# A change to a kernel

A Trainium2 kernel in raw Bass. Each change is traced through the code before it is run; then its result is given, and at the end why.

## The inputs

From the reference program:

~~~python
D_MODEL = 1024
BATCH = 1
SEQ = 256
DEPTH = 1
N_HEADS = 8
HEAD_DIM = 64
ATTN_WIDTH = N_HEADS * HEAD_DIM
ROPE_THETA = 10000.0
MOBA_BLOCK = 256
MOBA_TOPK = 3
Q_CHUNK = 64
SSM_GROUP_SIZE = 16
SSM_GROUPS = 32
SSM_WIDTH = SSM_GROUPS * SSM_GROUP_SIZE
SSM_STATE = 64
DT_MIN = 0.001
DT_MAX = 0.1
IN_WIDTH = SSM_WIDTH + 3 * ATTN_WIDTH + 2 * D_MODEL
N_EXPERTS = 32
TOP_K = 4
D_FF = D_MODEL
SWIGLU_ALPHA = 1.702
SWIGLU_LIMIT = 7.0
MOE_BLOCK = 128
NORM_EPS = 1e-6
NEG_INF = -1e30
DEPTH_2 = 2
NEG_INF_2 = -1e30
TINY = 1e-30
D_FF_2 = 2816
Q_BLOCK = 128
MLA_HEADS = 8
MLA_NOPE = 64
MLA_ROPE = 32
MLA_V = 64
MLA_Q_LORA = 256
MLA_KV_LORA = 128
GLA_HEADS = 4
GLA_DK = 64
GLA_DV = 128
GLA_GATE_RANK = 16
GLA_GATE_TAU = 16.0
GLA_CHUNK = 64
NSA_HEADS = 16
NSA_KV_GROUPS = 4
NSA_HEAD_DIM = 64
NSA_CMP_LEN = 32
NSA_CMP_STRIDE = 16
NSA_CMP_HIDDEN = 128
NSA_SEL_LEN = 64
NSA_TOP_N = 16
NSA_WINDOW = 512
NSA_Q_BLOCK = 64
NSA_FORCE_SCORE = 1e4
HY_IN = sum(HY_SPLITS)
def setup_inputs(seed=0):
    out = dict(first_inputs(seed))
    for name, value in second_inputs(seed + 1).items():
        if name != "x":
            out[name + "_2"] = value
    return out
def setup_inputs(seed=0):
    import zlib
    import numpy as np
    out = dict(_drawn_inputs(seed))
    spreads = {}
    factors = {'ffn_post_g': 3.179,
     'ssm_lam_re': 200.0,
     'b_gate': 8.0,
     'b_up': 8.0,
     'b_down': 8.0,
     'ffn_norm_2': 3.745,
     'mix_norm_2': 3.271,
     'mla_q_norm_2': 8.0,
     'mla_kv_norm_2': 8.0,
     'gla_b_a_2': 3.35,
     'gla_out_norm_2': 7.688,
     'nsa_pos_k_2': 21.42,
     'final_norm_2': 22.846,
     'nsa_pos_v_2': 23.142,
     'ssm_c_re': 4.657}
    for name, (base, spread) in spreads.items():
        noise = np.random.default_rng([zlib.crc32(name.encode()), seed]).standard_normal(out[name].shape)
        drawn = base * np.exp(spread * noise) if base else spread * noise
        out[name] = jnp.asarray(drawn.astype(out[name].dtype))
    for name, factor in factors.items():
        out[name] = (out[name] * factor).astype(out[name].dtype)
    return out
~~~

## The kernel

This version passes the check below. Parts that the changes do not touch are left out, as marked.

~~~python
from contextlib import ExitStack
import numpy as np
import concourse.bass as bass
from concourse import mybir
F32 = mybir.dt.float32
F32R = mybir.dt.float32r
BF16 = mybir.dt.bfloat16
I32 = mybir.dt.int32
ALU = mybir.AluOpType
ACT = mybir.ActivationFunctionType
AX_X = mybir.AxisListType.X
P = 128
S = 256
TT = S // P
D = 1024
KT = D // P
# ... lines 17 to 19 left out
E = 32
# ... lines 21 to 26 left out
STEP_WIDTH = 2 * STEP_GATE + STEP_TILES * D
# ... lines 28 to 30 left out
MOE_PIECE = 4096
MOE_PIECES = 6
MOE_RING = 8
# ... lines 34 to 90 left out
SIGNALS = """small_loaded step_dve step_act step_pool phase_end
# ... lines 92 to 98 left out
 router_pe router_dve router_exp y_init y_kept tie_loaded bias_loaded
# ... lines 100 to 106 left out
ROUTER_PE = {n: i + 1 for i, n in enumerate(["folded 0", "folded 1", "router_ready", "places_ready 1", "places_ready 2", "order_sum", "weights_T", "sorted_sum"])}
ROUTER_DVE = {n: i + 1 for i, n in enumerate(["folded_read 0", "folded_read 1", "chosen", "router_in", "keys_ready", "order_ready", "weights_ready", "flag_ready", "weights_T_done", "sorted_done"])}
# ... lines 109 to 120 left out
        self.src, self.width, self.slot, self.free, self.landed = src, width, slot, free, landed
class Part:
    def __init__(self, src, lo, width, slot, at, free, sem, landed):
        self.src, self.lo, self.width, self.slot, self.at, self.free, self.sem, self.landed = src, lo, width, slot, at, free, sem, landed
# ... lines 125 to 128 left out
def plan_ring(sig):
# ... lines 130 to 133 left out
    def item(name, src, width, done, slot=None):
# ... lines 135 to 140 left out
        order.append(plan[name])
# ... lines 142 to 152 left out
    def part(name, src, lo, width, slot, sub, done):
        count[slot, sub] += 16
        plan[name] = Part(src, lo, width, slot, 2048 * sub, held[slot, sub], sems[slot, sub], count[slot, sub])
        order.append(plan[name])
# ... lines 157 to 176 left out
    before = list(order)
# ... lines 178 to 193 left out
    for at, j in enumerate(NSA_ORDER):
# ... lines 195 to 229 left out
def ada_tensor(k, pe, j):
# ... lines 231 to 235 left out
    for kk, kt in enumerate(ADA_PARTS[part]):
# ... lines 237 to 294 left out
def ada_wide_scalar(k, act, i):
# ... lines 296 to 298 left out
    at = (2 + 2 * g) * D + c * 512
# ... lines 300 to 352 left out
def token_scale_vector(k, dve, i, squared=False):
    s, vs = k["sig"], k["vs"]
    dve.wait_ge(s["sumsq"], 2 * i + 2)
    dve.tensor_scalar(k["ss"][:, 2:4], k["ss"][:, 0:2], 1.0 / D, EPS, ALU.mult, ALU.add).then_inc(s["meansq"], 1)
# ... lines 357 to 413 left out
def norm_rows_vector(k, dve, i):
# ... lines 415 to 417 left out
    dve.tensor_scalar(k["ss"][:, 2:4], k["ss"][:, 0:2], 1.0 / D, EPS, ALU.mult, ALU.add).then_inc(s["meansq"], 1)
# ... lines 419 to 450 left out
def project_tensor(k, pe, names, base, ncols, src, kts, start, part=None, banks=(0, 1, 2, 3), norm=None):
    s = k["sig"]
    steps = list(part or range(2 * kts * len(names)))
    if norm is not None:
        steps[:2 * KT] = [t * KT + kt for half in range(2) for t in range(TT) for kt in range(half * KT // 2, (half + 1) * KT // 2)]
    for at, m in enumerate(steps):
# ... lines 457 to 473 left out
def project_read(k, eng, t, base, dsts, part=None, banks=(0, 1, 2, 3), norm=None):
    s = k["sig"]
    for j in part or range(len(dsts)):
# ... lines 477 to 486 left out
        elif norm is not None:
# ... lines 488 to 617 left out
def angles_of(k, q):
    if q == 1:
        scratch = k["rows"][:, 0:2 * D]
    elif q == 3:
# ... lines 622 to 678 left out
def ssm_tensor(k, pe):
# ... lines 680 to 691 left out
    def outputs(q):
# ... lines 693 to 698 left out
        for n_, (c, trig, part) in enumerate(((0, 0, 0), (1, 1, 1), (2, 0, 1), (2, 1, 0))):
# ... lines 700 to 761 left out
def turn_tensor(k, pe, jobs, base):
    s = k["sig"]
    for j, pieces in enumerate(jobs):
# ... lines 765 to 767 left out
        for src, n, col in pieces:
# ... lines 769 to 771 left out
def turn_read(k, eng, jobs, base, parity):
    s = k["sig"]
    for j, (dst, n, cols, *gain) in enumerate(jobs):
# ... lines 775 to 778 left out
        src = k["ps"][b % 4][0:n, 0:cols]
        if parity == 0:
            eng.activation(dst, src, ACT.Copy, scale=gain[0] if gain else 1.0).then_inc(s["heads_T_act"], 1)
        elif gain:
# ... lines 783 to 785 left out
def turn_one(k, pe, pieces, bank):
    for src, n, col in pieces:
# ... lines 788 to 790 left out
def turned_copy(k, eng, scalar, job, bank, ready):
    s = k["sig"]
    dst, n, cols, *gain = job
    src = k["ps"][bank][0:n, 0:cols]
    eng.wait_ge(s["heads_T"], ready)
    if scalar:
        eng.activation(dst, src, ACT.Copy, scale=gain[0] if gain else 1.0).then_inc(s["heads_T_act"], 1)
    elif gain:
# ... lines 799 to 804 left out
def attend_batches(batches, first_batch, first_pair):
    pair = first_pair
    for n, u in enumerate(batches):
# ... lines 808 to 811 left out
def attend_tensor(k, pe, batches, out_free=None, between=None):
# ... lines 813 to 830 left out
    def weigh(u):
# ... lines 832 to 834 left out
        elif u.first and out_free is not None:
# ... lines 836 to 850 left out
    for n, u in enumerate(batches):
# ... lines 852 to 857 left out
def attend_vector(k, dve, batches, scale):
# ... lines 859 to 868 left out
    def normalise(u):
# ... lines 870 to 878 left out
        for side in range(2):
            for t, (lo, hi) in enumerate(((0, P), (P, 3 * P))):
# ... lines 881 to 885 left out
    for n, u in enumerate(batches):
# ... lines 887 to 889 left out
def attend_scalar(k, act, batches, scale):
    s = k["sig"]
    def exps(u):
# ... lines 893 to 896 left out
        for side in range(2):
            for t, (lo, hi) in enumerate(((0, P), (P, 3 * P))):
# ... lines 899 to 909 left out
    for n, u in enumerate(batches):
# ... lines 911 to 916 left out
def moba_batches(k):
    out = []
    for h in range(0, HEADS, 2):
        out.append(Batch(
# ... lines 921 to 925 left out
def mla_batches(k):
    out = []
    for h in range(0, MLA_H, 2):
        out.append(Batch(
# ... lines 930 to 934 left out
def nsa_batches(k):
    out = []
    for h in range(0, NSA_H, 2):
        g, at = h // (NSA_H // NSA_G), 3 * h
        for br, (kT, v) in enumerate(((k["ksT"], k["nkv"]), (k["kwT"], k["nwv"]))):
            quad = 32 * (h // 2 % 4)
            out.append(Batch(
# ... lines 942 to 983 left out
        dve.tensor_tensor(k["catT"][:, u, :], m[:, 0:S], m[:, S:2 * S], ALU.add).then_inc(s["merged"], 1)
def out_tensor(k, pe, names, src, nxt=None):
    s = k["sig"]
    for u, (t, half) in enumerate(quarters(True)):
# ... lines 988 to 1007 left out
def post_norm_vector(k, dve, src, done, base, row):
    s, vs = k["sig"], k["vs"]
    def gained(u):
        half, t = divmod(u, 2)
        dve.wait_ge(done, u + 1)
        g = k["rows"][:, row * D + half * 512:row * D + (half + 1) * 512]
# ... lines 1014 to 1019 left out
    dve.tensor_scalar(k["ss"][:, 2:4], k["ss"][:, 0:2], 1.0 / D, EPS, ALU.mult, ALU.add).then_inc(s["post_mean"], 1)
# ... lines 1021 to 1034 left out
def moe_norm_vector(k, dve):
    s, vs = k["sig"], k["vs"]
    g = k["rows"][:, 5 * D:6 * D]
# ... lines 1038 to 1040 left out
    dve.tensor_scalar(k["ss"][:, 2:4], k["ss"][:, 0:2], 1.0 / D, EPS, ALU.mult, ALU.add).then_inc(s["post_mean"], 1)
# ... lines 1042 to 1059 left out
class Sweep:
# ... lines 1061 to 1066 left out
    def turned(self, w, late=False):
        return [e for e in self.events if e.turn_at == w and (e.v == w) == late]
    def downs(self, w, late=False):
        return [e for e in self.events if e.down_at == w and (self.pair_ends(w) and e.ends) == late]
# ... lines 1071 to 1078 left out
def moe_plan():
    units, events, plan = [], [], []
    for a in range(MOE_SWEEPS):
        new, done = len(units), len(events)
        for p, kind in enumerate(MOE_KINDS):
            spans = MOE_SPANS[kind]
            group = [Unit(len(units) + j, p, at, width) for j, (at, width) in enumerate(spans[a] if a < len(spans) else ())]
# ... lines 1086 to 1088 left out
            for u, i in order:
                e = Event(len(events), u, i)
                u.first, u.last = e.v if e.begins else u.first, e.v
                events.append(e)
# ... lines 1093 to 1096 left out
        plan.append(Sweep(units[new:], events[done:]))
    return plan
MOE_PLAN = moe_plan()
def moe_stream():
    out, last = [], {}
    for a, plan in enumerate(MOE_PLAN):
        for w in plan.slots:
            use = [(e, j) for e in plan.events if e.v == w for parts in e.gate_parts for j in parts]
            use += [(e, j) for e in plan.events if e.down_at == w for j in e.down_parts]
            for e, j in use:
                piece = (a, e.unit.p, j)
                if piece not in last:
                    out.append(piece)
# ... lines 1110 to 1112 left out
MOE_STREAM, MOE_LAST = moe_stream()
MOE_AHEAD = (0, 1, 2, 3, 5)
assert all(MOE_STREAM[n][:2] == (0, 0) for n in MOE_AHEAD)
MOE_PLACE = {piece: n for n, piece in enumerate(MOE_STREAM)}
def moe_piece(k, pe, sweep, p, j):
    n = MOE_PLACE[sweep, p, j]
    pe.wait_ge(k["moe_landed"][n % MOE_RING], 16 * (n // MOE_RING + 1))
    return k["pieces"][n % MOE_RING]
# ... lines 1121 to 1161 left out
def router_stats_vector(k, dve):
# ... lines 1163 to 1173 left out
    dve.tensor_scalar(k["ss"][:, 2:4], k["ss"][:, 0:2], 1.0 / D, EPS, ALU.mult, ALU.add).then_inc(s["meansq"], 1)
# ... lines 1175 to 1179 left out
def token_rows_vector(k, dve, t, part):
    s, vs = k["sig"], k["vs"]
    xn = k["xn"][:, t, :]
    if part == 0:
        vs.mark(dve.scalar_tensor_tensor(out=xn, in0=k["x"][:, t, :], scalar=k["ss"][:, 4 + t:5 + t], in1=k["rows"][:, 4 * D:5 * D], op0=ALU.mult, op1=ALU.mult))
    else:
        vs.wait()
        dve.tensor_tensor(xn, xn, k["rows"][:, 3 * D:4 * D], ALU.add).then_inc(s["xn_ready"], 1)
# ... lines 1188 to 1225 left out
def sort_tensor(k, pe):
    s = k["sig"]
    pe.wait_ge(s["router_dve"], ROUTER_DVE["weights_ready"])
    for kind, rows in enumerate((k["place"], k["wtok"])):
# ... lines 1230 to 1237 left out
def bias_tensor(k, pe):
    s = k["sig"]
    pe.wait_ge(s["tie_loaded"], 16)
    for t in range(TT):
        for half in range(2):
            mm = pe.matmul(k["ps"][6 - 4 * t + half][:, :], k["wT"][0:E, 1, t * P:(t + 1) * P], k["b_down"][0:E, half * 512:(half + 1) * 512], start=True, stop=True)
        mm.then_inc(s["y_init"], 1)
# ... lines 1245 to 1285 left out
        vs.mark(dve.scalar_tensor_tensor(out=k["place"][:, t, :], in0=k["ps"][5][:, t * E:(t + 1) * E], scalar=1.0, in1=k["chosen"][:, t, :], op0=ALU.add, op1=ALU.mult))
# ... lines 1287 to 1289 left out
    vs.mark(dve.tensor_scalar(k["place"][:, :, :], k["place"][:, :, :], 1.0, None, ALU.subtract))
# ... lines 1291 to 1313 left out
def bias_split_vector(k, dve):
    s, vs = k["sig"], k["vs"]
    lo, hi = slice(E, 2 * E), slice(2 * E, 3 * E)
    dve.wait_ge(s["bias_loaded"], 48)
    b, r, parts = k["b_gu"], k["b_rest"], k["b_parts"]
    vs.mark(dve.tensor_copy(parts[0:3 * E, :], b[0:3 * E, :]))
    vs.wait()
    vs.mark(dve.tensor_tensor(r[0:3 * E, :], b[0:3 * E, :], parts[0:3 * E, :], ALU.subtract))
    vs.wait()
    vs.mark(dve.tensor_copy(parts[hi, :], r[hi, :]))
    vs.mark(dve.tensor_copy(parts[lo, :], r[lo, :]))
    vs.wait()
    vs.mark(dve.tensor_tensor(r[hi, :], r[hi, :], parts[hi, :], ALU.subtract))
    vs.wait()
    dve.tensor_copy(parts[hi, :], r[hi, :]).then_inc(s["moe_bias"], 1)
def bias_vector(k, dve):
    s = k["sig"]
    dve.wait_ge(s["y_init"], 1)
    for half in range(2):
        dve.tensor_copy(k["total"][:, 0, half * 512:(half + 1) * 512], k["ps"][6 + half][:, :]).then_inc(s["y_kept"], 1)
def bias_scalar(k, act):
    s = k["sig"]
    act.wait_ge(s["y_init"], 2)
# ... lines 1337 to 1381 left out
def moe_tensor(k, pe, sweep):
# ... lines 1383 to 1392 left out
    def gate_up(e, between):
# ... lines 1394 to 1397 left out
        x = k["xeT"][:, q % 2, :, at:at + n]
# ... lines 1399 to 1402 left out
        for kh in range(2):
            w = {j // 2: moe_piece(k, pe, sweep, u.p, j) for j in e.gate_parts[kh]}
            for kk in range(4):
                kt = 4 * kh + kk
                for c, (i, h) in enumerate(tiles):
# ... lines 1408 to 1413 left out
        for c, (i, h) in enumerate(tiles):
# ... lines 1415 to 1423 left out
    def down(e):
# ... lines 1425 to 1433 left out
        for f in range(4):
            h, j = divmod(f, 2)
            for c, piece in enumerate(w):
                lo = j * P + (32 * (2 * c + h) if u.light else MOE_SLOTS * h)
                hid = k["moe_hT"][v % 4][:, lo:lo + u.width]
                for half in range(2):
                    at = f * D + half * 512
# ... lines 1441 to 1451 left out
    def bring_back(u, t):
# ... lines 1453 to 1459 left out
        elif 2 * c + t >= 1:
# ... lines 1461 to 1472 left out
    for w in plan.slots:
# ... lines 1474 to 1489 left out
        for e in plan.turned(w, late=True):
            turn(e)
        for e in plan.downs(w, late=True):
# ... lines 1493 to 1504 left out
    for half in range(2):
        total = k["total"][:, t, half * 512:(half + 1) * 512]
        ins = dve.tensor_tensor(total, total, k["ps"][base + half][:, :], ALU.add)
    ins.then_inc(done, 1)
def moe_flush_vector(k, dve, sweep, done):
    s = k["sig"]
    plan = MOE_PLAN[sweep]
    for w in plan.slots:
        if w not in plan.at:
            for u in plan.brought(w):
                for t in range(TT):
                    moe_add_vector(k, dve, plan, u, t, done if u is plan.units[-1] else s["moe_added"])
def moe_vector(k, dve, sweep):
    s, ms = k["sig"], k["ms"]
    plan = MOE_PLAN[sweep]
    def slots(at, n, times):
        return con(k, "time", at, at + n).unsqueeze(1).to_broadcast([P, times, n])
    def place_tokens(q):
        if q >= 1:
            dve.wait_ge(s["moe_xe"], q)
        for u in plan.units:
            if u.n // 2 == q:
                lo = u.n % 2 * MOE_SLOTS
                ins = dve.tensor_tensor(k["ones"][:, :, lo:lo + MOE_SLOTS], slots(u.at, MOE_SLOTS, 2), k["sorted"][:, 0, :, u.p:u.p + 1].to_broadcast([P, TT, MOE_SLOTS]), ALU.is_equal)
        ins.then_inc(s["moe_ones"], 1)
    def weigh_tokens(u):
        c, times = u.n, P // u.width
        if c >= 1:
            dve.wait_ge(s["moe_wT"], c)
        for t in range(TT):
            ins = dve.tensor_scalar(k["share"][:, t, :].rearrange("p (a b) -> p a b", a=times), slots(u.at, u.width, times), k["sorted"][:, 0, t, u.p:u.p + 1], k["sorted"][:, 1, t, u.p:u.p + 1], ALU.is_equal, ALU.mult)
        ins.then_inc(s["moe_weighed"], 1)
    def swiglu(e):
        v = e.v
        bank = k["ps"][v % 2]
        if v >= 1:
            dve.wait_ge(s["moe_act"], v)
        dve.wait_ge(s["moe_gu"], v + 1)
        dve.tensor_scalar(k["moe_gate"][:, :], bank[:, 0:256], LIMIT, None, ALU.min).then_inc(s["moe_gate"], 1)
        ms.mark(dve.tensor_scalar(k["moe_up"][:, :], bank[:, 256:512], LIMIT, -LIMIT, ALU.min, ALU.max))
        dve.wait_ge(s["moe_gate"], v + 1)
        ms.wait()
        ms.mark(dve.scalar_tensor_tensor(out=k["moe_up"][:, :], in0=k["moe_up"][:, :], scalar=1.0, in1=k["moe_gate"][:, :], op0=ALU.add, op1=ALU.mult))
        ms.wait()
        dve.wait_ge(s["moe_sig"], v + 1)
        if v >= 2:
            dve.wait_ge(s["moe_hid"], v - 1)
        dve.tensor_tensor(k["moe_h"][:, v % 2, :], k["moe_up"][:, :], k["moe_sg"][:, :], ALU.mult).then_inc(s["moe_act"], 1)
    if sweep == 0:
        dve.wait_ge(s["router_dve"], ROUTER_DVE["sorted_done"])
    q0 = plan.units[0].n // 2
# ... lines 1556 to 1562 stand in the diff
        back = plan.brought(w)
        e = plan.at.get(w)
        if e is None:
            continue
        for u in back:
            moe_add_vector(k, dve, plan, u, 0, s["moe_added"])
        swiglu(e)
        for u in back:
            moe_add_vector(k, dve, plan, u, 1, s["moe_added"])
        if e.ends:
            weigh_tokens(e.unit)
            if e.unit.n % 2 == 0 and e.unit.n + 4 <= plan.units[-1].n:
                place_tokens(e.unit.n // 2 + 2)
def moe_scalar(k, act, sweep):
    s = k["sig"]
    plan = MOE_PLAN[sweep]
    units = {u.n: u for each in MOE_PLAN for u in each.units}
    def gathered(q):
        act.wait_ge(s["moe_xe"], q + 1)
        if q >= 2:
            act.wait_ge(s["moe_gu"], units[2 * (q - 1)].first)
        for b in range(2):
            ins = act.activation(k["xeT"][:, q % 2, 4 * b:4 * b + 4, :].rearrange("p a b -> p (a b)"), k["ps"][4 + b][:, :], ACT.Copy)
        ins.then_inc(s["moe_xe_read"], 1)
    def turned(e):
        v = e.v
        act.wait_ge(s["moe_hid"], v + 1)
        if v >= 4:
            act.wait_ge(s["moe_down"], v - 3)
        act.activation(k["moe_hT"][v % 4], k["ps"][v % 2][:, 0:256], ACT.Copy).then_inc(s["moe_hid_read"], 1)
    def sigmoid(e):
        v = e.v
        act.wait_ge(s["moe_gate"], v + 1)
        if v >= 1:
            act.wait_ge(s["moe_act"], v)
        act.activation(k["moe_sg"][:, :], k["moe_gate"][:, :], ACT.Sigmoid, scale=ALPHA).then_inc(s["moe_sig"], 1)
    def results(u):
        c = u.n
        act.wait_ge(s["moe_down"], u.last + 1)
        if c >= 1:
            act.wait_ge(s["moe_share"], 2 * c)
        act.activation(k["y_sb"][:, :], k["ps"][2 + c % 2][:, :], ACT.Copy).then_inc(s["moe_y"], 1)
    def shares(u):
        c = u.n
        act.wait_ge(s["moe_wT"], c + 1)
        if c >= 1:
            act.wait_ge(s["moe_share"], 2 * c)
        act.activation(k["shareT"][:, :], k["ps"][6][:, 0:256], ACT.Copy).then_inc(s["moe_wT_read"], 1)
    gathered(plan.units[0].n // 2)
    if sweep == 0:
        bias_scalar(k, act)
    for w in plan.slots:
        for e in plan.turned(w):
            turned(e)
        if w in plan.at:
            sigmoid(plan.at[w])
        for e in plan.turned(w, late=True):
            turned(e)
        if plan.gathers(w):
            gathered(plan.at[w].unit.n // 2 + 1)
        for u in plan.shared(w):
            results(u)
            shares(u)
def moe_ahead(k, sp, n):
    a, p, j = MOE_STREAM[n]
    sp.dma_start(k["pieces"][n][:, :], k["src"]["moe"][MOE_PIECES * FIRST_EXPERT + j, :, :]).then_inc(k["moe_landed"][n], 16)
# ... lines 1629 to 1641 stand in the diff
            old = MOE_STREAM[n - MOE_RING]
# ... lines 1643 to 1650 stand in the diff
        if (a, p) == (0, 0):
            sp.dma_start(k["pieces"][slot][:, :], k["src"]["moe"][MOE_PIECES * FIRST_EXPERT + j, :, :]).then_inc(k["moe_landed"][slot], 16)
        else:
            sp.dma_start(k["pieces"][slot][:, :], k["src"]["moe"][bass.ds(MOE_PIECES * e[p] + j, 1), :, :].rearrange("o p n -> (o p) n")).then_inc(k["moe_landed"][slot], 16)
FFN_NORM = (2, 4, 5, 7)
FFN_LAST = FFN_STEPS - 1
def ffn_room(m, piece):
    return 3 if piece == 2 and m == FFN_LAST else piece
def ffn_acts(k, part, m):
    return k[part if m < FFN_LAST else part.replace("act", "last")][:, :, :]
def down_free(q, m):
    return downs_at(q, 0 if m == FFN_LAST else m)
def ffn_tensor(k, pe, q, nxt=None):
    s = k["sig"]
    base = FFN_STEPS * q
    half_kt = KT // 2
    def gate_up(m, piece):
        n = base + m
        pe.wait_ge(s["ffn_w_hi"], 2 * n + piece + 1)
        pe.wait_ge(s["ffn_w_lo"], 2 * n + piece + 1)
        if m == 0:
            i = FFN_NORM[q]
            pe.wait_ge(s["hT_act"], 2 * i + piece + 1)
            pe.wait_ge(s["hT_dve"], 2 * i + piece + 1)
        if piece == 0 and n >= 1:
            pe.wait_ge(s["act_ready"], n)
        for kk in range(half_kt):
            if m == 0 and piece == 0 and kk == 2:
                stream_turn_tensor(k, pe, FFN_NORM[q], 1)
            kt = piece * half_kt + kk
            w = [k[part][:, piece, kk * 512:(kk + 1) * 512] for part in ("ffn_hi", "ffn_lo")]
            for t in range(TT):
                h = [k[part][:, kt, t * P:(t + 1) * P] for part in ("hT_hi", "hT_lo")]
                mm = split_product(pe, k["ps"][2 * (n % 2) + t][:, :], h, w, kt == 0, kt == KT - 1)
        mm.then_inc(s["gu_ready"], 1)
    def turn(m):
        n = base + m
        pe.wait_ge(s["gu_drained"], n + 3)
        for ff in range(STEP_TILES):
            for t in range(TT):
                mm = pe.transpose(k["ps"][2 * (n % 2)][:, (ff * TT + t) * P:(ff * TT + t + 1) * P], k["sg"][:, t * STEP_COLS + ff * P:t * STEP_COLS + (ff + 1) * P], con(k, "ident"))
        mm.then_inc(s["actT_ready"], 1)
    def down(m):
        n = base + m
        pe.wait_ge(s["ffn_down_hi"], n + 1)
        pe.wait_ge(s["ffn_down_lo"], n + 1)
        pe.wait_ge(s["actT_hi"], n + 1)
        pe.wait_ge(s["act_ready"], n + 2)
        last = m == FFN_LAST
        def product(ff, t, half):
            acts = [ffn_acts(k, part, m)[:, ff, t * P:(t + 1) * P] for part in ("act_hi", "act_lo")]
            at = ff * D + half * 512
            return split_product(pe, k["ps"][4 + 2 * half + t][:, :], acts, [k[part][:, ffn_room(m, 2), at:at + 512] for part in ("ffn_hi", "ffn_lo")],
                                 m == 0 and ff == 0, last and ff == STEP_TILES - 1)
        if last:
            for u, (t, half) in enumerate(quarters(q < 3)):
# ... lines 1707 to 1735 left out
def ffn_vector(k, dve, q, gain):
# ... lines 1737 to 1765 left out
    for m in range(FFN_STEPS):
# ... lines 1767 to 1773 left out
        elif m + 1 == FFN_LAST:
# ... lines 1775 to 1786 left out
def ffn_weights_high(k, act, q, m, piece):
# ... lines 1788 to 1793 left out
    elif n >= 1:
        act.wait_ge(s["gu_ready"], 2 * (n - 1) + piece + 1)
    act.activation(k["ffn_hi"][:, ffn_room(m, piece), :], k["ring"][it.slot][:, piece * PIECE:(piece + 1) * PIECE], ACT.Copy).then_inc(s["ffn_down_hi"] if piece == 2 else s["ffn_w_hi"], 1)
def ffn_scalar(k, act, q, gain):
# ... lines 1798 to 1822 left out
    for m in range(FFN_STEPS):
# ... lines 1824 to 1830 left out
        elif m + 1 == FFN_LAST:
# ... lines 1832 to 1847 left out
def final_vector(k, dve):
# ... lines 1849 to 1855 left out
    def mean(t):
# ... lines 1857 to 1859 left out
        dve.tensor_scalar(k["ss"][:, 2 + t:3 + t], k["ss"][:, t:t + 1], 1.0 / D, EPS, ALU.mult, ALU.add).then_inc(s["meansq"], 1)
# ... lines 1861 to 1891 left out
def lora_squares_scalar(k, act, t):
    s = k["sig"]
    act.wait_ge(*((s["proj_act"], HY_BASE // 2 + 1) if t == 0 else (s["proj_dve"], HY_BASE // 2 + 1)))
    for c, (lo, w) in enumerate(((0, Q_LORA), (Q_LORA, KV_LORA))):
# ... lines 1896 to 1901 left out
def lora_norm_vector(k, dve):
# ... lines 1903 to 1909 left out
    for t in range(TT):
        for c, (lo, w) in enumerate(((0, Q_LORA), (Q_LORA, KV_LORA))):
# ... lines 1912 to 1918 left out
def gla_heads(k, g):
    pieces = [(k["hyb"][:, t, (2 * g + c) * P:(2 * g + c + 1) * P], P, (2 * c + t) * P) for c in range(2) for t in range(TT)]
    return pieces, ((k["gqT"], k["gkT"])[g][:, :, :].rearrange("p a b -> p (a b)"), P, 2 * S)
# ... lines 1922 to 1949 left out
        src = lora_bank(k, 4 * t + i)[:, 0:dst.shape[1]]
# ... lines 1951 to 1970 left out
def mla_turn_jobs(k):
    jobs, reads = [], []
    for rows, dst in ((k["mq"], k["mqT"]), (k["mk"], k["mkT"])):
        for b in range(4):
            jobs.append([(rows[:, t, h * MLA_QK:(h + 1) * MLA_QK], MLA_QK, ((h - 2 * b) * 2 + t) * P) for h in (2 * b, 2 * b + 1) for t in range(TT)])
            reads.append((dst[0:MLA_QK, 2 * b:2 * b + 2, :].rearrange("p a b -> p (a b)"), MLA_QK, 2 * S))
# ... lines 1977 to 2125 left out
def mla_turn_tensor(k, pe):
# ... lines 2127 to 2129 left out
    for j, pieces in enumerate(mla_turn_jobs(k)[0]):
        if j == 0:
            pe.wait_ge(s["proj_act"], HY_BASE // 2 + 4)
        elif j == 1:
            pe.wait_ge(s["proj_dve"], HY_BASE // 2 + 3)
        elif j == 3:
            pe.wait_ge(s["proj_dve"], HY_BASE // 2 + 4)
        elif j >= 4:
            pe.wait_ge(s["heads_T_act"] if j % 2 == 0 else s["heads_T_dve"], HY_HALF + 3 + (j - 4) // 2 + 1)
        turn_one(k, pe, pieces, j % 4)
    pe.wait_ge(s["heads_T_act"], HY_HALF + 7)
    pe.wait_ge(s["heads_T_dve"], HY_HALF + 7)
def mla_turn_read(k, eng, parity):
    for j, job in enumerate(mla_turn_jobs(k)[1]):
# ... lines 2144 to 2174 left out
def nsa_turn_jobs(k):
    jobs, reads = [], []
    def four(tile, dst, tiles):
        for b in range(tiles // 2):
            jobs.append([(tile(2 * b + c, t), P, (2 * c + t) * P) for c in range(2) for t in range(TT)])
            reads.append((dst[:, 2 * b:2 * b + 2, :].rearrange("p a b -> p (a b)"), P, 2 * S))
# ... lines 2181 to 2336 left out
def program(nc, src, out):
    ctx = ExitStack()
    with ctx:
# ... lines 2340 to 2344 left out
        k["moe_landed"] = [sem(f"moe_landed{i}") for i in range(MOE_RING)]
# ... lines 2346 to 2349 left out
        def place(stack, name, shape, dt=F32):
            t = stack.enter_context(nc.sbuf_tensor(name, shape, dt))
            k[name] = t
            return t
        a = ExitStack()
        pieces = [place(a, f"piece{i}", [P, MOE_PIECE]) for i in range(4)]
        place(a, "b_parts", [P, 4 * DFF // 2], BF16)
        a.close()
        ring = [place(ctx, f"slot{i}", [P, SLOT]) for i in range(3)]
        place(ctx, "x", [P, TT, D])
        a = ExitStack()
# ... lines 2361 to 2363 left out
        a.close()
        place(ctx, "hT", [P, KT, S])
        place(ctx, "xn", [P, TT, D])
        place(ctx, "consts", [P, CONST_W])
        place(ctx, "params", [P, PARAM_W])
        a = ExitStack()
        place(a, "work_first", [P, 2048])
        place(a, "act_lo", [P, STEP_TILES, S], F32R)
        a.close()
# ... lines 2373 to 2378 left out
        place(ctx, "rope", [P, 3, ANGLE_W])
        place(ctx, "sin", [P, ANGLE_W])
        place(ctx, "cos", [P, ANGLE_W])
        place(ctx, "ss", [P, 8])
        place(ctx, "ss4", [P, TT, 2])
        place(ctx, "stat", [P, 2, 8])
        place(ctx, "att", [P, 3, 4, 2, 2])
        place(ctx, "mask_b", [P, 2, P], BF16)
        place(ctx, "small", [P, 32])
        place(ctx, "quarter", [P, 1])
        place(ctx, "one_row", [P, P])
        place(ctx, "cond", [P, 3 * KT])
        place(ctx, "gcol", [P, 16])
        place(ctx, "fcol", [P, 32])
        place(ctx, "spare", [P, 1])
        place(ctx, "wtok", [P, TT, E])
        one = ExitStack()
        a = ExitStack()
        pieces.append(place(a, "piece4", [P, MOE_PIECE]))
        place(a, "ones", [P, TT, 2 * MOE_SLOTS])
        place(a, "share", [P, TT, 2 * MOE_SLOTS])
        place(a, "sorted", [P, 2, TT, E])
        place(a, "moe_hT_2", [P, 256])
        a.close()
        place(one, "rows", [P, 6 * D])
        k["qk"] = k["rows"][:, 0:2 * D].rearrange("p (t d) -> p t d", t=TT)
        k["ssm_a"], k["ssm_b"] = (work[:, i * 512:(i + 1) * 512].rearrange("p (a b) -> p a b", a=2) for i in range(2))
        k["ada_r"] = work[:, 1024:2560].rearrange("p (a b) -> p a b", a=3)
        mix = ExitStack()
        place(mix, "c_mix", [P, 4, SSM_TILES * 32])
        place(mix, "ssm_small", [P, 15 * SSM_TILES])
        place(mix, "uT", [P, 4, S])
        k["ysT"] = k["uT"]
        place(mix, "v", [P, TT, 512])
        a = ExitStack()
        place(a, "table", [P, 4, 2, SSM_Q, S])
        place(a, "ssm_r", [P, 2, 2, 2, S])
        a.close()
        tables = [k["table"][:, q, :, :, :].rearrange("p a b c -> p (a b c)") for q in range(4)]
        k["tmp_dve_mix"], k["tmp_pool"] = (tables[q].rearrange("p (a b) -> p a b", a=4) for q in range(2))
        k["ssm_sig"] = tables[2][:, 0:1024].rearrange("p (a b) -> p a b", a=2)
        a = ExitStack()
        place(a, "qkT", [P, 8, S])
        place(a, "yaT", [P, 4, S])
        place(a, "prob", [P, 2, 2, 3 * P])
        place(a, "probT", [P, 2, 2, 3 * P])
        place(a, "msig", [P, 2, 512])
        place(a, "catT", [P, KT, S])
        k["qT"], k["kT"] = k["qkT"][:, 0:4, :], k["qkT"][:, 4:8, :]
        a.close()
        mix.close()
# ... lines 2430 to 2438 stand in the diff
        place(a, "b_rest", [P, 2 * DFF])
# ... lines 2440 to 2445 stand in the diff
        k["moe_hT"] = [work[:, 1280:1536], work[:, 1536:1792], k["moe_hT_2"][:, :], k["wr"][:, :]]
        place(moe, "cum", [P, TT * E])
        place(moe, "router_c", [P, E])
        place(moe, "top8", [P, TT, 8])
        for name in ("keys", "perm", "most"):
            place(moe, name, [P, E])
        place(moe, "perm_b", [P, E], BF16)
        place(moe, "counts", [P, 4])
        place(moe, "order", [P, E], I32)
        place(moe, "crowded", [P, 1], I32)
        k["moe_gate"], k["moe_sg"], k["moe_up"] = work[:, 0:256], work[:, 256:512], work[:, 512:768]
        k["junk_row"] = work[:, 0:1024]
        k["moe_h"] = work[:, 768:1280].rearrange("p (a b) -> p a b", a=2)
        k["y_sb"], k["shareT"] = work[:, 1792:2304], work[:, 2304:2560]
        k["lgT"] = work[:, 512:768]
        k["wT"] = k["y_sb"].rearrange("p (a b) -> p a b", a=2)
        k["pieces"] = pieces
        k["total"] = k["hT"][:, :, :].rearrange("p a b -> p (a b)").rearrange("p (t d) -> p t d", t=TT)
        moe.close()
        one.close()
        k["ring"] = first["ring"] = ring
        first.update({n: k[n] for n in ("b_down", "b_gu", "b_rest", "b_parts", "logits", "wexp", "wT", "chosen", "place", "over", "level", "cum", "top8", "keys", "wr", "router_c", "lgT",
                                          "perm", "perm_b", "counts", "order", "most", "crowded", "ones", "share", "sorted", "xeT", "moe_gate", "moe_sg", "moe_up",
                                          "moe_h", "junk_row", "moe_hT", "y_sb", "shareT", "pieces", "total")})
        ffn = ExitStack()
        for name in ("ffn_hi", "ffn_lo"):
            place(ffn, name, [P, 4, PIECE], F32R)
        for name in ("hT_hi", "hT_lo"):
            place(ffn, name, [P, KT, S], F32R)
        place(ffn, "act_hi", [P, STEP_TILES, S], F32R)
        k["final_row"] = work[:, 512:1536]
        ffn.close()
        hy = ExitStack()
        second = dict(k)
        def place2(stack, target, name, shape):
            target[name] = stack.enter_context(nc.sbuf_tensor(f"{name}_{'h' if target is second else 'n'}", shape, F32))
        for name, shape in (("hya", [P, TT, HYA]), ("hyb", [P, TT, 512]), ("hyv", [P, TT, 512]), ("hyr", [P, TT, 512]), ("beside", [P, 2 * PIECE - TT * (HYA + 3 * 512)]), ("catT", [P, KT, S]), ("lora_n", [P, TT, 384]),
                            ("loraT", [P, 3, S]), ("mq", [P, TT, 768]), ("mkv", [P, TT, 1024]), ("tmp_pool", [P, 4, 128])):
            place2(hy, second, name, shape)
        second["mkT"] = k["hT"]
        for name, shape in (("mk", [P, TT, 768]), ("mqT", [P, MLA_H, S]), ("gaT", [P, S])):
            place2(hy, second, name, shape)
        a = ExitStack()
        for name, shape in (("prob", [P, 2, 2, 3 * P]), ("probT", [P, 2, 2, 3 * P])):
            place2(a, second, name, shape)
        a.close()
        for name, shape in (("gqT", [P, 2, S]), ("gkT", [P, 2, S]), ("gz", [P, 2, S]), ("gla", [P, 2, S]), ("gb", [P, 2, S]), ("gd", [P, 2, S]),
                            ("ge", [P, 3, 2, S]), ("gdec", [P, 2, NCH]), ("kdecT", [P, 2, S]), ("qintraT", [P, 2, S])):
            place2(hy, second, name, shape)
        second["tmp_dve"] = work[:, 0:512].rearrange("p (a b) -> p a b", a=4)
        second["AT"] = work[:, 512:1536].rearrange("p (a b c) -> p a b c", a=2, b=4)
        second["kdec"] = work[:, 1536:2048].rearrange("p (a b c) -> p a b c", a=TT, b=2)
        second["qinterT"] = work[:, 2048:2560].rearrange("p (a b) -> p a b", a=2)
        second["state"] = second["lora_n"][:, :, :].rearrange("p a b -> p (a b)").rearrange("p (a b c) -> p a b c", a=2, b=3)
        second["rsig"], second["rsig2"] = k["xn"][:, :, 0:512], k["xn"][:, :, 512:1024]
        hy.close()
        third = dict(k)
        ns = ExitStack()
        for name, shape in (("nq", [P, TT, 1024]), ("kcv", [P, TT, 512]), ("nkv", [P, TT, 512]), ("catT", [P, KT, S]), ("nwv", [P, TT, 512]), ("kd", [P, TT, 2, NSA_G, 2, HD]),
                            ("tmp_pool", [P, 4, 512]), ("nqT", [P, 8, S]), ("ksT", [P, 4, S]), ("kwT", [P, 4, S]), ("gates", [P, TT, 48]),
                            ("vcmp", [P, 2, 2 * HD]), ("cp", [P, TT, NSA_H, 16]), ("cpT", [P, 2, S]), ("cs", [P, TT, NSA_H])):
            place2(ns, third, name, shape)
        a = ExitStack()
        for name, shape in (("kcvT", [P, 4, S]), ("blk", [P, CMP_LEN, NSA_G, N_CMP]), ("hidT", [P, 2, NSA_G * N_CMP]), ("hid_v", [P, NSA_G, 2, 16]), ("kcr", [P, S]), ("kcmp", [P, NSA_G, 2, HD]),
                            ("kcmpT", [P, NSA_G, 2, N_CMP])):
            place2(a, third, name, shape)
        a.close()
        a = ExitStack()
        for name, shape in (("prob", [P, 2, 2, 3 * P]), ("probT", [P, 2, 2, 3 * P])):
            place2(a, third, name, shape)
        a.close()
        ns.close()
        block = ctx.enter_context(nc.Block())
        f = first
        gain = {}
        lo = PARAM_AT["ffn_g"][0]
        for q in range(4):
            gain["ffn", q] = k["params"][:, lo + q * KT:lo + (q + 1) * KT]
        lo = PARAM_AT["mix_g"][0]
        for q in range(2):
            gain["mix", q] = k["params"][:, lo + q * KT:lo + (q + 1) * KT]
        moba, mla, nsa = moba_batches(f), mla_batches(second), nsa_batches(third)
        qk_jobs = [[(k["xn"][:, t, (2 * b + c) * P:(2 * b + c + 1) * P], P, (2 * c + t) * P) for c in range(2) for t in range(TT)] for b in range(4)]
        qk_reads = [(f["qkT"][:, 2 * b:2 * b + 2, :].rearrange("p a b -> p (a b)"), P, 2 * S) for b in range(4)]
        qkv_dst = [f["qk"][:, :, 0:512], f["qk"][:, :, 512:1024], f["v"]]
        mix_bank = lambda half, t: k["ps"][4 + 2 * half + t][:, :]
        @block.sync
        def _(sp):
            def stream(items):
                for it in items:
                    if it.free is not None:
                        sp.wait_ge(*it.free)
                    name, i = it.src
                    if isinstance(it, Part):
                        sp.dma_start(k["ring"][it.slot][:, it.at:it.at + it.width], src[name][i, :, it.lo:it.lo + it.width]).then_inc(it.sem, 16)
                        continue
                    sp.dma_start(k["ring"][it.slot][:, 0:it.width], src[name][i, :, 0:it.width]).then_inc(k["landed"][it.slot], 16)
            s = k["sig"]
            sp.dma_start(f["cond"][:, 2 * KT:3 * KT], src["c"]).then_inc(s["cond_loaded"], 16)
            sp.dma_start(k["posi"][:, :], src["pos"]).then_inc(s["small_loaded"], 16)
            sp.dma_start(k["consts"][:, :], src["consts"]).then_inc(s["small_loaded"], 16)
            sp.dma_start(k["params"][:, :], src["params"]).then_inc(s["small_loaded"], 16)
            sp.dma_start(k["x"][:, :, :], src["x"].rearrange("o (t p) d -> p (o t) d", p=P)).then_inc(s["x_loaded"], 16)
            stream(before)
# ... lines 2550 to 2564 stand in the diff
            sp.dma_start(k["final_row"][:, :], src["final_norm"]).then_inc(s["final_loaded"], 16)
            for t in range(TT):
                sp.wait_ge(k["sig"]["xn_ready"], 2 * 8 + t + 1)
                sp.dma_start(out.rearrange("o (t p) d -> p (o t) d", p=P)[:, t, :], k["xn"][:, t, :]).then_inc(k["sig"]["stored"], 16)
            sp.wait_ge(k["sig"]["stored"], 16 * TT)
        @block.scalar
        def _(act):
            s = k["sig"]
            for each in (k, f, second, third):
                each["acs"] = Steps(act, s["step_act"]) if each is k else k["acs"]
            cond_scalar(f, act)
            act.wait_ge(s["small_loaded"], 48)
            ssm_prep_scalar(f, act, 0)
            act.wait_ge(s["x_loaded"], 16)
            act.drain().then_inc(s["x_ready"], 2)
            norm_stats_scalar(k, act, 0)
            ssm_prep_scalar(f, act, 1)
            angles_scalar(f, act)
            ssm_trig_scalar(f, act, 0)
            first_norm_scalar(f, act)
            ssm_trig_scalar(f, act, 1)
            act.wait_ge(s["proj_ready"], 1)
            act.activation(f["uT"][:, 0:2, :].rearrange("p a b -> p (a b)"), k["ps"][0][:, :], ACT.Copy).then_inc(s["proj_act"], 1)
            ssm_trig_scalar(f, act, 2)
            ssm_trig_scalar(f, act, 3)
            project_read(f, act, 0, 2, qkv_dst, (0,), (2, 3))
            gelu_scalar(f, act, 0)
            project_read(f, act, 0, 2, qkv_dst, (1,), (2, 3))
            gelu_scalar(f, act, 1)
            for i in range(4):
                ada_wide_scalar(f, act, i)
            project_read(f, act, 0, 2, qkv_dst, (2,), (2, 3))
            gelu_scalar(f, act, 2)
            gelu_scalar(f, act, 3)
            for i in range(4, 8):
                ada_wide_scalar(f, act, i)
            glu_scalar(f, act)
            end_phase(k, act, 2)
            turn_read(f, act, qk_reads, 0, 0)
            attend_scalar(f, act, moba, HD ** -0.5)
            merge_scalar(f, act)
            sqrt_table_scalar(f, act)
            router_weights_scalar(f, act)
            post_norm_scalar(f, act, s["out_ready"], (1, 2, 3, 4), mix_bank, s["mix_square"], 0)
            router_stats_scalar(f, act)
            router_scalar(f, act)
            sweeps(f, act, moe_scalar)
            sqrt_table_scalar(f, act)
            moe_norm_scalar(f, act)
            ffn_weights_high(k, act, 0, 0, 0)
            ffn_scalar(k, act, 0, gain["ffn", 0])
# ... lines 2616 to 2653 left out
            nsa_turn_read(third, act, 6, 5)
            nsa_turn_read(third, act, 8, 0)
            attend_scalar(third, act, nsa, HD ** -0.5)
            act.wait_ge(s["out_ready"], 9)
            ffn_weights_high(k, act, 3, 0, 0)
            ffn_weights_high(k, act, 3, 0, 1)
            ffn_scalar(k, act, 3, gain["ffn", 3])
            sqrt_table_scalar(k, act)
            final_scalar(k, act)
        @block.vector
        def _(dve):
            s = k["sig"]
            for each in (k, f, second, third):
                each["vs"] = Steps(dve, s["step_dve"]) if each is k else k["vs"]
            f["ms"] = Steps(dve, s["moe_step"])
            cond_vector(f, dve)
            dve.wait_ge(s["small_loaded"], 48)
            ssm_prep_vector(f, dve)
            norm_rows_vector(k, dve, 0)
            angles_vector(f, dve)
            ssm_angles(f, dve, 0)
            ssm_angles(f, dve, 1)
            ada_vector(f, dve, 0)
            ada_columns_vector(f, dve)
            first_norm_vector(f, dve)
            ssm_mix_vector(f, dve)
            dve.drain().then_inc(s["ssm_prep_dve"], 1)
            ssm_angles(f, dve, 2)
            k["vs"].mark(dve.tensor_copy(k["mask_b"][:, 0, :], con(k, "causal")))
            k["vs"].mark(dve.tensor_copy(k["mask_b"][:, 1, :], con(k, "ident")))
            dve.wait_ge(s["proj_ready"], 2)
            dve.tensor_copy(f["uT"][:, 2:4, :].rearrange("p a b -> p (a b)"), k["ps"][1][:, :]).then_inc(s["proj_dve"], 1)
            ssm_vector(f, dve, range(0, 3))
            ssm_angles(f, dve, 3)
            ssm_vector(f, dve, range(3, 6))
            project_read(f, dve, 1, 2, qkv_dst, (0,), (2, 3))
            ssm_vector(f, dve, range(6, 9))
            ada_vector(f, dve, 1)
            ssm_vector(f, dve, range(9, 11))
            project_read(f, dve, 1, 2, qkv_dst, (1,), (2, 3))
            ssm_vector(f, dve, range(11, 16))
            ssm_skip(f, dve, 3)
            ada_vector(f, dve, 2)
            project_read(f, dve, 1, 2, qkv_dst, (2,), (2, 3))
            for t in range(TT):
                dve.wait_ge(*((s["proj_act"], 3) if t == 0 else (s["proj_dve"], 3)))
                rope_rotate(dve, k["vs"], k["xn"][:, t, :].rearrange("p (h x) -> p h x", h=16), f["qk"][:, t, :].rearrange("p (h x) -> p h x", h=16), 16, 32,
                            angle(k, k["cos"], f"a{t}"), angle(k, k["sin"], f"a{t}"), f["tmp_dve_mix"])
                dve.drain().then_inc(s["rows_dve"], 1)
            ssm_gate_vector(f, dve)
            end_phase(k, dve, 2)
# ... lines 2705 to 2710 stand in the diff
            sort_vector(f, dve)
            sweeps_vector(f, dve)
            moe_norm_vector(f, dve)
            ffn_weights_low(k, dve, 0, 0, 0)
            ffn_vector(k, dve, 0, gain["ffn", 0])
            for u in range(4):
                ffn_add_vector(k, dve, 0, u)
            mixer_norm_vector(k, dve, 3, gain["mix", 0])
            hy_read(second, dve, 1, 0)
            lora_norm_vector(second, dve)
            turned_copy(second, dve, False, rank_rows(second)[1], 7, HY_T + 1)
            turned_copy(second, dve, False, lora_rows(second, 1)[1], 5, HY_T + 3)
            gla_gate_vector(second, dve)
            hy_read(second, dve, 1, 1)
            for t in range(TT):
                lora_read(second, dve, 1, t)
            mla_rows(second, dve, k["vs"], 1, s["rows_dve"], second["tmp_dve"])
            hy_read(second, dve, 1, 2)
            turned_copy(second, dve, False, gla_heads(second, 0)[1], 4, HY_T + 5)
            gla_keys_vector(second, dve)
            gla_state_vector(second, dve)
            gla_silu_vector(second, dve, 0)
            gla_norm_vector(second, dve)
            hy_read(second, dve, 1, 3)
            gla_silu_vector(second, dve, 1)
            gla_out_vector(second, dve)
            mla_turn_read(second, dve, 1)
            attend_vector(second, dve, mla, MLA_QK ** -0.5)
            turned_copy(second, dve, False, gla_turn_jobs(second)[1][1], 1, HY_T + 16)
            ffn_weights_low(k, dve, 1, 0, 0)
            out_add_vector(second, dve, 4, 0)
            ffn_weights_low(k, dve, 1, 0, 1)
            for u in range(1, 3):
                out_add_vector(second, dve, 4, u)
            ffn_norm_vector(k, dve, 4, gain["ffn", 1], 0)
            out_add_vector(second, dve, 4, 3)
            ffn_vector(k, dve, 1, gain["ffn", 1])
            for u in range(3):
                ffn_add_vector(k, dve, 1, u)
            ffn_norm_vector(k, dve, 5, gain["ffn", 2], 0)
            ffn_add_vector(k, dve, 1, 3)
            ffn_vector(k, dve, 2, gain["ffn", 2])
            for u in range(4):
                ffn_add_vector(k, dve, 2, u)
            mixer_norm_vector(k, dve, 6, gain["mix", 1])
            nsa_read(third, dve, 1, 0)
            cmp_clear_vector(third, dve)
            nsa_turn_read(third, dve, 1, 5)
            cmp_blocks_vector(third, dve)
            nsa_read(third, dve, 1, 1)
            cmp_hidden_vector(third, dve)
# ... lines 2762 to 2927 left out
def expert_pieces(gate, up, down_):
    n = gate.shape[0]
    both = np.stack([w.reshape(n, 2, 4, P, MOE_STEPS, 2, 256) for w in (gate, up)], axis=6)
    gate_up = both.transpose(0, 4, 1, 3, 2, 5, 6, 7).reshape(n, 2 * MOE_STEPS, P, MOE_PIECE)
    rows = down_.reshape(n, MOE_STEPS, 4, P, D).transpose(0, 1, 3, 2, 4).reshape(n, MOE_STEPS, P, MOE_PIECE)
    return np.concatenate([gate_up, rows], axis=1).reshape(n * MOE_PIECES, P, MOE_PIECE)
def ffn_pieces(gate, up, down_):
# ... lines 2935 to 2937 left out
    return np.concatenate([gate_up, down_.reshape(n, STEP_TILES, P, D).transpose(0, 2, 1, 3).reshape(n, P, -1)], axis=2)
# ... lines 2939 to 2969 left out
def layout(a):
# ... lines 2971 to 3002 left out
    arr["b_down"] = w["b_down"]
    arr["final_norm"] = np.broadcast_to(a["final_norm_2"], (P, D))
    rows = lambda v: np.repeat(v.reshape(4, 512), 32, axis=0)
    none = np.ones(D, np.float32)
    gains = np.stack([none, w["mix_pre_g"], w["mix_post_g"], none, w["ffn_pre_g"], w["ffn_post_g"]]).reshape(3, ADA_GROUP)
    arr["ada"] = np.zeros((9, P, SLOT), np.float32)
    for g in range(3):
        cols = slice(g * ADA_GROUP, (g + 1) * ADA_GROUP)
        by_kt = by_tile(w["ada_w"][:, cols])
        for part, kts in enumerate(ADA_PARTS):
            arr["ada"][3 * g + part, :, 0:len(kts) * ADA_GROUP] = flat(by_kt[:, list(kts), :])
# ... lines 3014 to 3018 left out
    arr["merge"] = np.stack([flat(by_tile(gs[:, m:m + 256]), by_tile(ga[:, m:m + 256]), by_tile(w["w_ssm_branch"][:, m:m + 256]),
                                  by_tile(w["w_attn_branch"][:, m:m + 256])) for m in range(0, D, 256)])
    arr["w_out"] = column_items(w["w_out"], 512)
    arr["moe"] = expert_pieces(w["w_gate"], w["w_up"], w["w_down"])
# ... lines 3023 to 3030 left out
    for j, it in enumerate(items):
# ... lines 3032 to 3037 left out
    kcv = np.stack([part[1].reshape(D, NSA_G, HD), part[2].reshape(D, NSA_G, HD)], axis=2).reshape(D, 512)
# ... lines 3039 to 3044 left out
def kernel(**inputs):
# ... lines 3046 to 3049 left out
    src = {n: nc.dram_tensor(f"in_{n}", v.shape, mybir.dt.from_np(v.dtype), kind="ExternalInput").ap() for n, v in arrays.items()}
    out = nc.dram_tensor("out", (1, S, D), F32, kind="ExternalOutput").ap()
# ... lines 3052 to 3054 left out
~~~

## The check

Each version is built for the chip and then run in the instruction-level simulator with its race detector on. The run must end, and the outputs must be finite and agree with the reference within bounds. A version can fail by a data race, a semaphore race, a deadlock, NaN or inf, wrong values, a read of memory that it has not written, or a refusal by the build. The simulator fills memory that was never written with NaN and refuses most reads of bytes that still belong to an earlier tile.

## Change 1, to the kernel above

~~~diff
--- before.py
+++ after.py
@@ -1556,7 +1556,6 @@
     place_tokens(q0)
     if sweep == 0:
         token_rows_vector(k, dve, 1, 1)
-        bias_split_vector(k, dve)
         bias_vector(k, dve)
     place_tokens(q0 + 1)
     for w in plan.slots:
@@ -1629,13 +1628,15 @@
 def moe_sync(k, sp, sweep):
     s = k["sig"]
     e = {}
-    for n, (a, p, j) in enumerate(MOE_STREAM):
+    late = [n for n in range(MOE_RING) if n not in MOE_AHEAD and MOE_STREAM[n][:2] == (0, 0)]
+    for n in [n for n in range(MOE_RING) if n not in late] + late + list(range(MOE_RING, len(MOE_STREAM))):
+        a, p, j = MOE_STREAM[n]
         if a != sweep or n in MOE_AHEAD:
             continue
         if p not in e and (a, p) == (0, 0):
             e[p] = FIRST_EXPERT
         elif p not in e:
-            if a == 0 and len(e) == 1:
+            if (a, p) == (0, 1):
                 sp.wait_ge(s["router_dve"], ROUTER_DVE["order_ready"])
             e[p] = sp.value_load(k["order"][0:1, p:p + 1], min_val=0, max_val=E - 1)
         if n >= MOE_RING:
@@ -1643,8 +1644,6 @@
             sp.wait_ge(s["moe_gu"] if old[2] < 4 else s["moe_down"], MOE_LAST[old] + 1)
         elif n == 4:
             sp.wait_ge(s["xn_ready"], 4)
-        elif n == 6:
-            sp.wait_ge(s["y_init"], 2)
         elif n == 7:
             sp.wait_ge(s["moe_bias"], 1)
         slot = n % MOE_RING
@@ -2430,9 +2429,6 @@
         first = dict(k)
         moe = ExitStack()
         pieces.append(place(moe, "piece5", [P, MOE_PIECE]))
-        a = ExitStack()
-        place(a, "b_down", [P, D])
-        a.close()
         pieces.append(place(moe, "piece6", [P, MOE_PIECE]))
         a = ExitStack()
         place(a, "b_gu", [P, 2 * DFF])
@@ -2440,6 +2436,7 @@
         a.close()
         pieces.append(place(moe, "piece7", [P, MOE_PIECE]))
         place(moe, "xeT", [P, 2, KT, 2 * MOE_SLOTS])
+        k["b_down"] = k["xeT"][:, 1, :, :].rearrange("p a b -> p (a b)")
         for name in ("logits", "wexp", "chosen", "place", "over", "level"):
             place(moe, name, [P, TT, E])
         place(moe, "wr", [P, KT * E])
@@ -2550,15 +2547,15 @@
             sp.wait_ge(s["merge_ready"], 8)
             moe_ahead(f, sp, 0)
             sp.wait_ge(s["merged"], KT)
-            moe_ahead(f, sp, 5)
-            sp.dma_start(f["b_down"][0:E, :], src["b_down"]).then_inc(s["tie_loaded"], 16)
             for j in range(3):
                 sp.dma_start(f["b_gu"][j * E:(j + 1) * E, :], src["b_gu"]).then_inc(s["bias_loaded"], 16)
+            moe_ahead(f, sp, 5)
             sp.wait_ge(s["out_ready"], 2)
             moe_ahead(f, sp, 1)
             moe_ahead(f, sp, 2)
             sp.wait_ge(s["out_ready"], 4)
             moe_ahead(f, sp, 3)
+            sp.dma_start(f["b_down"][0:E, :], src["b_down"]).then_inc(s["tie_loaded"], 16)
             sweeps_sync(f, sp)
             stream(after)
             sp.wait_ge(s["out_ready"], 12)
@@ -2705,6 +2702,7 @@
             turn_read(f, dve, qk_reads, 0, 1)
             attend_vector(f, dve, moba, HD ** -0.5)
             merge_vector(f, dve)
+            bias_split_vector(f, dve)
             post_norm_vector(f, dve, mix_bank, s["mix_square"], 0, 2)
             router_stats_vector(f, dve)
             router_vector(f, dve)
~~~

### Trace

1. The hunks in order.
 - `moe_vector`: the call `bias_split_vector(k, dve)` leaves sweep 0. It uses `b_gu`, `b_rest`, `b_parts`, `bias_loaded`, `moe_bias`.
 - `moe_sync`: the order of the first eight pieces changes through `late`; the `order_ready` test becomes `(a, p) == (0, 1)`.
 - `moe_sync`: the `y_init` 2 wait before piece 6 goes.
 - Allocation: `b_down` no longer lies under `piece6`.
 - Allocation: `b_down` becomes a view of `xeT[:, 1]`.
 - sync stream: the three `b_gu` loads go before `moe_ahead(f, sp, 5)`; the `b_down` load goes after `moe_ahead(f, sp, 3)`.
 - vector stream: `bias_split_vector(f, dve)` now stands between `merge_vector` and `post_norm_vector`.

2. Shape of the new `b_down`. `gathered` copies a 512-column bank into `xeT[:, q % 2, 4 * b:4 * b + 4, :]`, so 4 * 2 * MOE_SLOTS = 512 and MOE_SLOTS = 64. `xeT[:, 1]` is then 8 * 128 = 1024 fp32, which equals D. The DMA fills `[0:E, :]` and `bias_tensor` reads `[0:E, half * 512:...]`. The shape fits.

3. Is `b_down` overwritten before its read? `gathered` with q = 0 writes `xeT[:, 0]`, a disjoint half. The first write of `xeT[:, 1]` is `gathered` with q = 1, later on the scalar queue than `bias_scalar`, which does `act.wait_ge(s["y_init"], 2)`. Both `bias_tensor` increments follow the reads. This closes.

4. Piece order. `MOE_AHEAD` is (0, 1, 2, 3, 5) and is asserted to be of unit (0, 0). The candidates for `late` are 4, 6 and 7. With six pieces per expert and index 5 still in (0, 0), the order appears to be 0, 1, 2, 3, 5, 6, 7, 4, 8 on. The full `MOE_STREAM` depends on left-out constants. Piece 6 then waits for `order_ready`, piece 7 for `moe_bias` 1, piece 4 for `xn_ready` 4. Could this lock? `order_ready` and `moe_bias` come from the vector queue: the split runs before the router, and its own wait needs only the `b_gu` DMAs, issued after `merged` reaches KT. None of these needs a piece 4, 6 or 7, so no cycle is visible.

5. Piece 6 without its `y_init` wait. The wait protected `b_down` under `piece6`. That alias is gone, and the load stands after `out_ready` 4 on the sync queue. This closes.

6. Placement of the moe buffers. `mix.close()` comes before `moe = ExitStack()`, both inside `one` after `rows`, so both start at one base. Relative bytes:
 - `piece5` 0 to 16384.
 - `piece6` 16384 to 32768. The removed `b_down` was in a closed stack, so nothing shifts.
 - `b_gu` is 2 * DFF fp32. `expert_pieces` gives DFF = MOE_STEPS * 512, and 3 * MOE_STEPS = 6, so DFF = 1024. `b_gu` is 32768 to 40960.
 - `b_rest` 40960 to 49152.
 - `piece7` 32768 to 49152.
 - `xeT` 49152 to 57344, with `b_down` at 53248 to 57344.

7. Placement of the mix buffers, from the same base. SSM_TILES = 32 groups * 64 states / 128 = 16, which agrees with the sixteen `ssm_vector` units.
 - `c_mix` 4 * 512 * 4 = 8192, ends at 8192.
 - `ssm_small` 240 * 4 = 960, ends at 9152.
 - `uT` 4096, ends at 13248.
 - `v` 4096, ends at 17344.
 - `qkT` 8192, ends at 25536.
 - `yaT` 4096, ends at 29632.
 - `prob` 6144, ends at 35776.
 - `probT` 6144, ends at 41920.
 - `msig` 4096, ends at 46016.
 - `catT` 8192, 46016 to 54208.

8. Does the `b_down` DMA hit live `catT`? It overlaps 53248 to 54208. It is issued after `sp.wait_ge(s["out_ready"], 4)`, the end of the four output quarters that read `catT`. This closes.

9. Does the `b_gu` DMA hit live data? 32768 to 40960 lies in `prob` and `probT`. It is issued after `merged` KT, and attention precedes the merge. It does not touch `catT`. This closes.

10. Does the moved split write hit live `catT`? The first step writes `b_parts`; the second is `dve.tensor_tensor(r[0:3 * E, :], b[0:3 * E, :], parts[0:3 * E, :], ALU.subtract)`, with `r` = `b_rest`, partitions 0 to 95, bytes 40960 to 49152. `catT` starts at 46016, so 3136 bytes are shared: `catT[:, 0]` to `catT[:, 2]` and the first 64 bytes of `catT[:, 3]`. `catT` is what `merge_vector` just produced with `then_inc(s["merged"], 1)`, and the output projection contracts over all eight of its tiles in each quarter.

11. What orders the write with those reads? The split waits only on `bias_loaded` 48 and on its own vector steps. The `bias_loaded` DMAs follow `merged` KT, which is precisely when the output matmuls may start. No `out_ready` wait stands between: the sync queue reaches its `out_ready` waits after the `b_gu` loads, and `post_norm_vector` with its per-quarter waits now follows the split. In the kernel before the change the split came after `post_norm_vector`, the router and the sort, well behind the last `catT` read. The Trainium skill's architecture page says engines run in parallel and order only through semaphores, so nothing orders the vector write with the TensorE reads.

12. Could the matmuls be finished anyway by the time the write runs? Four quarters of eight 512-column matmuls come to at least 32 * 0.21 = about 7 µs at one pass each, and the later quarters start after the earlier ones. The load takes a couple of µs and the first copy a couple more. An accident of timing would not be an order in any case. The lines of the loop body in `out_tensor` are left out, but no wait in them could hold back the vector queue.

13. `b_parts` moved earlier too. It lies at 65536 to 69632 from the first piece; with slots of three 2048-column parts (24576 bytes) it is in the tail of slot 2, beyond the 4096 columns of a `w_out` item. The last merge item there was consumed before `merged` KT, if the unseen ring plan rotates as it seems to. No further fault is shown here.

14. Ranking. The `b_rest` write over `catT` is on every schedule unordered with TensorE's reads and is met right after the merge. It may also corrupt the mixer output, but the race detector meets the conflict first. The relocation of `b_down` and the new piece order hold. The forecast is a data race in SBUF between the vector split and the output projection.

Verdict before the run: it fails with a data race (chance of passing: 5 in 100).

### Result

The version failed with a data race.

~~~text
RaceCondition: Single-core race (core 0)
WRITE(b_rest) without proper synchronization with prior op READ(catT) which is PE instruction #621, but this WRITE is only synchronized with PE instructions through #596.
Prior Instruction I-19080 :  PE Matmult wait:S[landed2]>=112 out=[dt.float32@bank_set+3072:[[4096, 128], [1, 512]]] in=[dt.float32@slot2_set:[[6144, 128], [1, 512]], dt.float32@catT_set:[[2048, 128], [1, 128]]] start_tensor_calc=True stop_tensor_calc=False tile_size=(128, 128) tile_position=(0, 0) 
Current Instruction I-12289 : DVE TensorTensor wait:S[step_dve]>=262 out=[dt.float32@b_rest_set:[[2048, 96], [1, 2048]]] in=[dt.float32@b_gu_set:[[2048, 96], [1, 2048]], dt.bfloat16@b_parts_set:[[2048, 96], [1, 2048]]] op=AluOpType.subtract  update:S[step_dve]++1
~~~

## Trying a fix

Steps 10 and 11 found this fault: PE Matmult #621 reads `catT`, and the DVE subtract writes `b_rest` while synchronized only through PE #596. The split must follow all four output quarters, so its call goes behind `post_norm_vector`, whose waits on `mix_square` likely cover them.

~~~diff
--- before.py
+++ after.py
@@ -2703,6 +2703,6 @@
             attend_vector(f, dve, moba, HD ** -0.5)
             merge_vector(f, dve)
+            post_norm_vector(f, dve, mix_bank, s["mix_square"], 0, 2)
             bias_split_vector(f, dve)
-            post_norm_vector(f, dve, mix_bank, s["mix_square"], 0, 2)
             router_stats_vector(f, dve)
             router_vector(f, dve)
~~~

`gained(u)` waits for `mix_square` u + 1, and the squares are likely taken after `out_ready`, so every quarter's `catT` reads come before the `b_rest` write. The split still precedes the router and piece 7. No space or semaphore total changes. The main risk is a hidden fault in the new piece order or in `b_down` over `xeT[:, 1]`, whose exact stream and remaining users are partly unprinted. Chance of passing: 80 in 100.

The patched version passed the check.

The patched version passed: the conflict between the `b_rest` write and the `catT` reads is gone, though the patched version was not run on a chip. The patch cures the fault. It gives up running the split before the post norm, but keeps it ahead of the router. That `mix_square` covers all four quarters was a guess at left-out lines. A wait for `out_ready` 4 before the `b_rest` write was another place to mend, untested.

## Why change 1 failed

The deciding rule comes from the Trainium skill's architecture page: engines run in parallel and only semaphores order them. In the kernel before the change, `post_norm_vector`, the router and the sort came ahead of the split on the vector queue, so the wait for the output quarters protected the `b_rest` write. A chip could feed overwritten `catT` values into the output projection. That is not run.

The trace in hindsight. The forecast was right. Steps 10 and 11 decided it, and they hold. The row lengths of 2048 for `b_rest` and `catT` in the message confirm the sizes of those two tiles in steps 6 and 7. Step 4's piece order, step 8's count of output quarters and step 13's ring rotation rest on left-out lines. The patched version keeps the new order and the `b_down` view, and the split still stands ahead of the router; its pass shows no fault from these in the simulator.

To carry over. When a block is moved earlier past the code whose waits protected it, lay out in bytes every scratch tile it writes, not just the one its DMA fills, against tiles another engine may still be reading or writing.
